# A change to a kernel

A Trainium2 kernel in raw Bass. Each change is traced through the code before it is run; then its result is given, and at the end why.

## The inputs

From the reference program:

~~~python
D_MODEL = 1024
BATCH = 1
SEQ = 512
DEPTH = 2
HEAD_DIM = 64
A_HEADS = 8
A_KV_HEADS = 2
B_HEADS = 8
B_KV_HEADS = 2
IDX_HEADS = 8
IDX_DIM = 64
WINDOW = 128
BLOCK = 128
TOPK_MAX = 256
ROPE_THETA = 10000.0
D_FF = ((-(-8 * D_MODEL // 3)) + 255) // 256 * 256
ALPHA = (2.0 * DEPTH) ** 0.25
BETA = (8.0 * DEPTH) ** -0.25
A_Q = A_HEADS * HEAD_DIM
A_KV = A_KV_HEADS * HEAD_DIM
B_Q = B_HEADS * HEAD_DIM
B_KV = B_KV_HEADS * HEAD_DIM
I_Q = IDX_HEADS * IDX_DIM
I_K = IDX_DIM
I_W = IDX_HEADS
_PIECES = [A_Q, A_KV, A_KV, B_Q, B_KV, B_KV, I_Q, I_K]
SPLITS = [int(v) for v in np.cumsum(_PIECES)]
D_IN = SPLITS[-1] + I_W
kernel_name = "hybrid_swa_sink_dsa_deepnorm_adaln"
_drawn_inputs = setup_inputs
def setup_inputs(seed: int = 0) -> dict:
    key = jax.random.key(seed)
    ks = jax.random.split(key, 20)
    f32 = jnp.float32
    nrm = lambda k, shape, s: jax.random.normal(k, shape, f32) * s
    x = nrm(ks[0], (BATCH, SEQ, D_MODEL), 1.0)
    c = nrm(ks[1], (BATCH, D_MODEL), 1.0)
    offset = jax.random.randint(ks[2], (BATCH, 1), 0, 1024, dtype=jnp.int32)
    positions = offset + jnp.arange(SEQ, dtype=jnp.int32)[None, :]
    w_ada = nrm(ks[3], (DEPTH, D_MODEL, 6 * D_MODEL), 0.5 * D_MODEL ** -0.5)
    b_ada = nrm(ks[4], (DEPTH, 6 * D_MODEL), 0.01)
    col_scale = np.ones((D_IN,), np.float32)
    col_scale[SPLITS[1]:SPLITS[2]] = BETA
    col_scale[SPLITS[4]:SPLITS[5]] = BETA
    w_in = nrm(ks[5], (DEPTH, D_MODEL, D_IN), D_MODEL ** -0.5) * jnp.asarray(col_scale)
    attn_sinks = nrm(ks[6], (DEPTH, A_HEADS), 1.0)
    g_a = 1.0 + nrm(ks[7], (DEPTH, A_Q), 0.02)
    g_b = 1.0 + nrm(ks[8], (DEPTH, B_Q), 0.02)
    w_o = nrm(ks[9], (DEPTH, A_Q + B_Q, D_MODEL), BETA * (A_Q + B_Q) ** -0.5)
    ln1_g = 1.0 + nrm(ks[10], (DEPTH, D_MODEL), 0.02)
    ln1_b = nrm(ks[11], (DEPTH, D_MODEL), 0.02)
    w_gate = nrm(ks[12], (DEPTH, D_MODEL, D_FF), D_MODEL ** -0.5)
    w_up = nrm(ks[13], (DEPTH, D_MODEL, D_FF), D_MODEL ** -0.5)
    w_down = nrm(ks[14], (DEPTH, D_FF, D_MODEL), BETA * D_FF ** -0.5)
    ln2_g = 1.0 + nrm(ks[15], (DEPTH, D_MODEL), 0.02)
    ln2_b = nrm(ks[16], (DEPTH, D_MODEL), 0.02)
    return {"x": x, "c": c, "positions": positions, "w_ada": w_ada, "b_ada": b_ada,
            "w_in": w_in, "attn_sinks": attn_sinks, "g_a": g_a, "g_b": g_b, "w_o": w_o,
            "ln1_g": ln1_g, "ln1_b": ln1_b, "w_gate": w_gate, "w_up": w_up, "w_down": w_down,
            "ln2_g": ln2_g, "ln2_b": ln2_b}
def setup_inputs(seed=0):
    import zlib
    import numpy as np
    out = dict(_drawn_inputs(seed))
    spreads = {}
    factors = {'attn_sinks': 4.013, 'g_a': 6.032, 'g_b': 5.72}
    for name, (base, spread) in spreads.items():
        noise = np.random.default_rng([zlib.crc32(name.encode()), seed]).standard_normal(out[name].shape)
        drawn = base * np.exp(spread * noise) if base else spread * noise
        out[name] = __import__('jax').numpy.asarray(drawn.astype(out[name].dtype))
    for name, factor in factors.items():
        out[name] = (out[name] * factor).astype(out[name].dtype)
    return out
~~~

## The kernel

This version passes the check below. Parts that the changes do not touch are left out, as marked.

~~~python
from contextlib import ExitStack
import numpy as np
import concourse.bass as bass
from concourse import mybir
F32 = mybir.dt.float32
F32R = mybir.dt.float32r
I32 = mybir.dt.int32
ALU = mybir.AluOpType
ACT = mybir.ActivationFunctionType
P = 128
D_MODEL, SEQ, DEPTH = 1024, 512, 2
HD = 64
# ... lines 13 to 20 left out
T = SEQ // P
KD = D_MODEL // P
HALF = D_MODEL // 2
FC = D_FF // P
FG = (12, FC - 12)
PW = 1024
CW = (512, 328, 512, 256, 512)
CK = (2, 2, 2, 4, 2)
CP = tuple(KD // k for k in CK)
C0P = tuple(sum(CP[:c]) for c in range(5))
WO_P = sum(CP)
GU_P = (WO_P + 8, WO_P + 8 + 2 * FG[0] + FG[0])
DN_P = (GU_P[0] + 2 * FG[0], GU_P[1] + 2 * FG[1])
NP = DN_P[1] + FG[1]
RING = 4
assert NP % RING == 0 and NP == 92 and D_MODEL == 1024 and SEQ == 512
PHASES = [(C0P[c], CP[c]) for c in range(5)] + [(WO_P, 4), (WO_P + 4, 4)]
for _g in range(2):
    PHASES += [(DN_P[_g], FG[_g] // 2), (DN_P[_g] + FG[_g] // 2, FG[_g] // 2)]
# ... lines 40 to 45 stand in the diff
SC_AT = (None, 0, 256, 640)
SC_W = 1152
P_RING = 4
QB_BANK = 5
# ... lines 50 to 76 left out
SUM_FIRST = ((1, 3, 5, 7), (8, 9, 10))
# ... lines 78 to 82 left out
def keys_of(unit):
    kind, t = unit
    lo = max(t - 1, 0) * P if kind == "A" else 0
    return lo, (t + 1) * P
def build_trunk(nc, x, c_col, positions, inv_freq, weights, w_ada, b_ada, b_gate, ln_col, ln_row, sinks, g_col, out):
    with ExitStack() as ctx:
        def sb(name, shape, dt=F32, on=ctx):
            return on.enter_context(nc.sbuf_tensor(name, shape, dt))
        def sem(name):
            return ctx.enter_context(nc.semaphore(name))
        bank = [ctx.enter_context(nc.psum_tensor(f"bank{i}", [P, 512], F32)) for i in range(8)]
        w_raw = sb("w_raw", [P, RING, PW])
# ... lines 95 to 100 stand in the diff
        ada_w = sb("ada_w", [P, RING, PW])
        ada_acc = sb("ada_acc", [P, 2, PW])
        gt_row = sb("gt_row", [P, D_MODEL])
        g_row = sb("g_row", [P, D_MODEL])
        b_row = sb("b_row", [P, D_MODEL])
# ... lines 106 to 149 left out
        first_ada += [queries[:, n * PW:(n + 1) * PW] for n in range(4)]
        first_ada += [keys[:, n * PW:(n + 1) * PW] for n in range(2)]
        first_ada += [pT[:, 2 * n:2 * n + 2, :].rearrange("p a s -> p (a s)") for n in range(2)]
        first_ada += [pq[:, 0, 2 * n:2 * n + 2, :].rearrange("p a s -> p (a s)") for n in range(2)]
        first_ada += [pk[:].rearrange("p t n -> p (t n)"), g_row[:]]
        with ExitStack() as ffn:
            gu_hi = sb("gu_hi", [P, FG[0], SEQ], F32R, on=ffn)
            gu_lo = sb("gu_lo", [P, FG[0], SEQ], F32R, on=ffn)
# ... lines 158 to 163 stand in the diff
        x_in = [sem(f"x_in{i}") for i in range(T)]
        small_in = sem("small_in")
        pos_in = sem("pos_in")
        row_in = sem("row_in")
# ... lines 168 to 172 left out
        hi_ready = sem("hi_ready")
        lo_ready = sem("lo_ready")
        piece_used = sem("piece_used")
# ... lines 176 to 214 left out
        z_done = sem("z_done")
        xhat_ready = sem("xhat_ready")
        affine_done = sem("affine_done")
        gate_read = sem("gate_read")
        gu_ready = sem("gu_ready")
        gu_hi_ready = sem("gu_hi_ready")
        gu_lo_ready = sem("gu_lo_ready")
        ada_used = sem("ada_used")
# ... lines 223 to 231 left out
        gate_in = [sem("gate_in0"), sem("gate_in1")]
        gt_spread = sem("gt_spread")
        gt_taken = sem("gt_taken")
# ... lines 235 to 240 stand in the diff
        def ring_place(n):
            return n if n < ASIDE[0] else n - len(ASIDE)
        def ring_lap(n):
            return (ring_place(n) - 2 * KD) // RING + 1
# ... lines 245 to 248 left out
        def converted(l, p):
            return l * NP + p + 1
        def used(l, p):
            return RING + l * NP + p + 1
# ... lines 253 to 256 left out
        def slot(l, p):
            return (l * NP + p) % RING
# ... lines 259 to 276 left out
        def at_tile(stage, t):
            return T * stage + t + 1
# ... lines 279 to 288 left out
        def at_z(l, q, t):
            return 24 * l + 4 * (q - WO0) + t + 1
        def rs_index(l, r):
            return 16 * l + r
        def qk_bank(c, t):
# ... lines 294 to 299 stand in the diff
            return bank[3 + n % 2] if n < QB_FREE else bank[(QB_BANK, 3, 4)[(n - QB_FREE) % 3]]
        def on_dve(u, h):
            return u >= 6 and h in DVE_HEADS
        dve_heads = 2 * len(DVE_HEADS)
        def wait_pT(eng, l, u, h):
            flat = [(a, b) for a in range(8) for b in range(HEADS) if (a, b) <= (u, h)]
            n_dve = sum(on_dve(a, b) for a, b in flat)
            if on_dve(u, h):
                eng.wait_ge(pT_dve, l * dve_heads + n_dve)
            else:
                eng.wait_ge(pT_act, l * (64 - dve_heads) + len(flat) - n_dve)
# ... lines 311 to 313 left out
        def rope_views(c, t):
            heads = (8, 4, 8, 2, 8)[c]
            v = pk[:, t, 0:heads * HD] if c in (1, 3) else pq[:, (c // 2) % 2, t, :]
            parts = scratch if c % 2 == 0 else gt_row
            return heads, [a.rearrange("p (h d) -> p h d", h=heads)
                           for a in (v, parts[:, 0:heads * HD], parts[:, 512:512 + heads * HD])]
        def rotate(engine, c, t, src=None):
# ... lines 321 to 331 left out
        block = ctx.enter_context(nc.Block())
# ... lines 333 to 359 left out
        def _(pool):
            fetched = [2 * KD]
            def ada_fetch(upto):
                while fetched[0] < upto:
                    n = fetched[0]
                    if n in ASIDE:
                        fetched[0] += 1
                        continue
                    pool.wait_ge(ada_used, ring_place(n) - RING + 1)
                    if n < 2 * KD + RING:
                        pool.wait_ge(mod_reduced, 2)
                    pool.dma_start(ada_w[:, n % RING, :], w_ada[n // KD, n % KD]).then_inc(ada_in[n % RING], 16)
                    fetched[0] += 1
# ... lines 373 to 398 left out
            def gained_low_half(l, j):
# ... lines 400 to 402 left out
                nc.gpsimd.tensor_tensor(w_lo[:, p % RING, :], w_raw[:, p % RING, :],
                                        w_hi[:, p % RING, :].bitcast(F32), ALU.subtract).then_inc(lo_ready, 1)
            def affine(stage, t):
                pool.wait_ge(row_in, 32 * stage)
                pool.wait_ge(x_transposed, at_tile(stage, t))
# ... lines 408 to 412 left out
                for half in range(2):
                    cols = slice(half * HALF, (half + 1) * HALF)
                    m = nc.gpsimd.tensor_tensor(xs[:, t, cols], xs[:, t, cols], b_row[:, cols], ALU.add)
                m.then_inc(affine_done, 1)
            def ln_rows(stage):
                if stage > 1:
# ... lines 419 to 424 stand in the diff
            nc.gpsimd.memset(ones[:], 1.0).then_inc(consts, 1)
            pool.wait_ge(pool_step, 3)
            nc.gpsimd.affine_select(out=ident[:], in_=ident[:], compare_op=ALU.not_equal, fill=1.0, base=0,
                                    pattern=[[-1, P]], channel_multiplier=1).then_inc(consts, 1)
            nc.gpsimd.affine_select(out=band[:, 0:P], in_=band[:, 0:P], compare_op=ALU.is_ge, fill=NEG, base=-1,
                                    pattern=[[1, P]], channel_multiplier=-1).then_inc(consts, 1)
            nc.gpsimd.affine_select(out=band[:, P:2 * P], in_=band[:, P:2 * P], compare_op=ALU.is_ge, fill=NEG,
                                    base=0, pattern=[[-1, P]], channel_multiplier=1).then_inc(consts, 1)
            summed = 0
            for g in range(2):
                first, total = SUM_FIRST[g][:2]
# ... lines 436 to 442 left out
            for l in range(DEPTH):
# ... lines 444 to 480 left out
                for i in range(64 + LAG_ROOT):
                    if i in ROPE_AT:
                        rope(l, 4, ROPE_AT.index(i))
                    if i == ROPE_AT[-1]:
                        pool.wait_ge(roped, at_roped(l, 4, T - 1))
                        pool.dma_start(scratch[:], b_gate[2 * l].to_broadcast([P, D_MODEL])).then_inc(gate_in[0], 16)
# ... lines 487 to 490 left out
                    if i in GAIN_AT:
                        gain(l, GAIN_AT.index(i))
                    if i in WO_AT:
                        gained_low_half(l, WO_AT.index(i))
                if l == 0:
                    ada_fetch(5 * KD + RING)
                ln_rows(2 * l + 1)
                for t in range(T):
# ... lines 499 to 511 stand in the diff
        @block.tensor
        def _(pe):
            nc.tensor.sem_inc(piece_used, RING)
            def wait_piece(l, p):
                pe.wait_ge(hi_ready, converted(l, p))
                pe.wait_ge(lo_ready, converted(l, p))
            def split_product(dst, a_hi, a_lo, b_hi, b_lo, first, last):
# ... lines 519 to 542 left out
            def first_mod(g, vector, first):
                if not vector:
                    pe.wait_ge(ada_summed, (3, 5)[g])
                part = ada_acc[:, g, :] if vector else first_ada[SUM_FIRST[g][1]]
# ... lines 547 to 577 left out
            def accumulate(l, q, j0, j1, a_hi, a_lo, nk, width, wait_tile, wait_rows=None):
                p0, n = PHASES[q]
                for j in range(j0, j1):
# ... lines 581 to 583 left out
                    for t in range(T):
                        if j == 0:
                            wait_tile(t)
                        rows = slice(t * P, (t + 1) * P)
# ... lines 588 to 811 left out
            def head_values(l, u, h):
                kind, t = UNITS[u]
                lo, hi = keys_of(UNITS[u])
# ... lines 815 to 834 left out
            def project_qb(l, t, j):
# ... lines 836 to 840 left out
                rows = slice(t * P, (t + 1) * P)
# ... lines 842 to 851 left out
            def out_first(l, t):
# ... lines 853 to 858 left out
                rows = slice(t * P, (t + 1) * P)
# ... lines 860 to 872 left out
            def attention(l):
                in_bank2 = ("chunk", 3)
                for i in range(64 + LAG_Y):
# ... lines 876 to 892 left out
                        out_first(l, WO0_ORDER[i - 64 - LAG_V])
                    if i in QB_AT:
                        transpose_q(l, 4, QB_AT.index(i), in_bank2)
                        in_bank2 = ("qb", QB_AT.index(i))
# ... lines 897 to 902 stand in the diff
                def first_product(j, half):
                    cols = slice(half * 256, (half + 1) * 256)
                    dst = bank[b0 + j][:, cols]
                    s = (s0 + j) % RING
                    def product_of(w_part, h_part, first=False, last=False):
                        for k in range(KD):
                            m = pe.matmul(dst, w_part[:, s, k * P:(k + 1) * P], h_part[:, k, cols],
                                          start=first and k == 0, stop=last and k == KD - 1)
                        return m
                    if half == 0:
                        pe.wait_ge(gate_read if j % 2 == 0 else gu_ready, gu_before(l, g) + j // 2 + 1)
                        pe.wait_ge(z_done, at_z(l, WO1, j))
                        pe.wait_ge(hi_ready, converted(l, GU_P[g] + j))
                    if j == 0:
                        pe.wait_ge(h_hi, at_tile(2 * l + 1, 2 * half + 1))
# ... lines 918 to 930 left out
                def product(j, cols):
                    s = (s0 + j) % RING
                    for k in range(KD):
                        w = slice(k * P, (k + 1) * P)
                        m = split_product(bank[b0 + j][:, cols], w_hi[:, s, w], w_lo[:, s, w],
                                          hT_hi[:, k, cols], hT_lo[:, k, cols], k == 0, k == KD - 1)
                    return m
# ... lines 938 to 961 left out
            def down(l, g, half):
                q = DN00 + 2 * g + half
                last = (g, half) == (1, 1)
# ... lines 965 to 1005 left out
            for l in range(DEPTH):
# ... lines 1007 to 1045 left out
                for t in range(T):
                    finish_tile(l, WO1, t, hT_hi, hT_lo, wait_wo1)
                    if t == 0:
                        pe.wait_ge(z_done, at_z(l, WO0, T - 1))
# ... lines 1050 to 1056 stand in the diff
        def _(act):
            conv = [0]
            def convert(l, upto):
                while conv[0] < min(l * NP + upto, DEPTH * NP):
                    p = conv[0]
                    if WO_P <= p % NP < WO_P + 8:
                        act.wait_ge(weight_gained, 8 * l + p % NP - WO_P + 1)
                    else:
                        act.wait_ge(raw_in[p % RING], 16 * (p // RING + 1))
                    act.wait_ge(piece_used, p + 1)
                    nc.scalar.activation(w_hi[:, p % RING, :], w_raw[:, p % RING, :], ACT.Copy).then_inc(hi_ready, 1)
                    conv[0] += 1
# ... lines 1069 to 1133 left out
            def relu(l, i, h):
                act.wait_ge(idx_scored, 24 * l + 8 * i + h + 1)
                part = index_bank(h)[:, 0:(IDX_TILES[i] + 1) * P]
                nc.scalar.activation(part, part, ACT.Relu).then_inc(relu_done, 1)
            def exponential(l, u, h):
                lo, hi = keys_of(UNITS[u])
# ... lines 1140 to 1144 left out
            def copy_p(l, u, h):
                lo, hi = keys_of(UNITS[u])
# ... lines 1147 to 1164 left out
            def split_y(l, u):
                kind, t = UNITS[u]
# ... lines 1167 to 1190 left out
            def feed(l, g):
                p0 = GU_P[g]
                f0 = gu_before(l, g)
                s0 = slot(l, p0)
                with act.Fori(0, FG[g] // 2) as i:
                    for f in range(2):
                        act.wait_ge(piece_used, i * 4 + used(l, p0 + 2 * f))
                        nc.scalar.activation(silu_g[:, f, :], bank[GU_BANK[g] + 2 * f][:], ACT.Silu)\
                            .then_inc(gate_read, 1)
                        for j in (2 * f + 4, 2 * f + 5):
                            s = (s0 + j) % RING
                            act.wait_ge(raw_in[s], i * 16 + 16 * ((l * NP + p0 + j) // RING + 1))
                            act.wait_ge(piece_used, i * 4 + (l * NP + p0 + j + 1))
                            nc.scalar.activation(w_hi[:, s, :], w_raw[:, s, :], ACT.Copy).then_inc(hi_ready, 1)
                        act.wait_ge(gu_ready, i * 2 + (f0 + f + 1 + 2))
# ... lines 1206 to 1211 stand in the diff
            for dst, src in ((modb[:], b_ada), (lnc[:], ln_col), (gcol[:], g_col)):
                act.dma_start(dst, src).then_inc(small_in, 16)
            act.dma_start(nsink[:], sinks.to_broadcast([P, DEPTH, HEADS])).then_inc(small_in, 16)
            act.wait_ge(c_in, 16)
            nc.scalar.activation(cc[:, 1, :], cc[:, 0, :], ACT.Silu).then_inc(rope_table, 1)
            nc.scalar.sem_inc(gate_read, 2)
# ... lines 1218 to 1229 left out
            for l in range(DEPTH):
# ... lines 1231 to 1268 left out
                convert(l, GU_P[0] + 3)
                for t in range(2, T):
                    build_h(2 * l + 1, t, 0, GU_P[0] + 4)
                feed(l, 0)
# ... lines 1273 to 1280 stand in the diff
                        build_h(2 * l + 2, t, 4, 0)
                    convert(l + 1, 3)
                    for t in range(2, T):
                        build_h(2 * l + 2, t, 4, 4)
            n = rs_index(DEPTH - 1, 12 + T - 1)
# ... lines 1286 to 1289 left out
        def _(dve):
            steps = [0]
            top_step = {t: 0 for t in IDX_TILES}
            conv = [0]
# ... lines 1294 to 1297 left out
            def convert(l, upto):
                while conv[0] < min(l * NP + upto, DEPTH * NP):
                    p = conv[0]
                    dve.wait_ge(hi_ready, p + 1)
                    if WO_P + 4 <= p % NP < WO_P + 8:
                        dve.wait_ge(weight_gained, 8 * l + p % NP - WO_P + 1)
                        dve.wait_ge(lo_ready, p)
                    nc.vector.tensor_tensor(w_lo[:, p % RING, :], w_raw[:, p % RING, :],
                                            w_hi[:, p % RING, :].bitcast(F32), ALU.subtract).then_inc(lo_ready, 1)
                    conv[0] += 1
# ... lines 1308 to 1313 left out
            def first_vector(g):
                for i, n in enumerate(VECTOR_FIRST[g]):
# ... lines 1316 to 1319 left out
                    for half in range(2):
                        cols = slice(half * HALF, (half + 1) * HALF)
                        done = 8 * g + 2 * i + half
# ... lines 1323 to 1652 left out
            def feed(l, g):
# ... lines 1654 to 1657 left out
                def low_half(i, j):
                    s = (s0 + j) % RING
                    dve.wait_ge(hi_ready, i * 4 + converted(l, p0 + j))
                    nc.vector.tensor_tensor(w_lo[:, s, :], w_raw[:, s, :], w_hi[:, s, :].bitcast(F32),
                                            ALU.subtract).then_inc(lo_ready, 1)
# ... lines 1663 to 1674 left out
                for i0, i1 in ((0, 1), (1, 5), (5, 6)) if with_ada else ((0, FG[g] // 2),):
                    with dve.Fori(i0, i1) as i:
                        for f in range(2):
# ... lines 1678 to 1687 left out
                            nc.vector.tensor_tensor(gu_lo[:, at, :], gu[:, f:f + 1, :],
                                                    gu_hi[:, at, :].bitcast(F32), ALU.subtract)\
                                .then_inc(gu_lo_ready, 1)
                            dve.wait_ge(gu_lo_ready, i * 2 + (f0 + f + 1))
                        if with_ada and i1 == 5:
                            dve.wait_ge(mod_reduced, i + 4)
                            for half in range(2):
                                nc.vector.tensor_reduce(mod_sum[:, 4 * half:4 * half + 4],
                                                        bank[2 + half][:].rearrange("p (k s) -> p k s", k=4),
                                                        mybir.AxisListType.X, ALU.add).then_inc(mod_summed, 1)
                            dve.wait_ge(mod_summed, i * 2)
                            nc.vector.tensor_tensor(mod[:, bass.ds(i + 4, 1), :], mod_sum[:].unsqueeze(1),
                                                    modb[:, bass.ds(i + 4, 1), :], ALU.add).then_inc(mod_taken, 1)
# ... lines 1701 to 1706 stand in the diff
            dve.wait_ge(rope_table, 1)
            first_vector(0)
            first_vector(1)
# ... lines 1710 to 1712 left out
            step(nc.vector.tensor_scalar(nsink[:], nsink[:], -1.0, None, ALU.mult))
# ... lines 1714 to 1723 left out
            for l in range(DEPTH):
# ... lines 1725 to 1775 left out
                convert(l, DN_P[0] + 5)
                take_gate(l, 1, 4)
                for t in range(2, T):
                    affine(2 * l + 1, t)
# ... lines 1780 to 1794 stand in the diff
                    residual(l, DN10, t, False)
                convert(l, NP)
                if l + 1 < DEPTH:
                    last_tiles(l, DN11, 4)
# ... lines 1799 to 1815 left out
    for half in range(2):
# ... lines 1817 to 1837 left out
def kernel(x, c, positions, w_ada, b_ada, w_in, attn_sinks, g_a, g_b, w_o,
# ... lines 1839 to 1850 left out
    rows = np.stack([np.stack([g, b]) for l in range(DEPTH)
                     for g, b in ((ln1_g[l], ln1_b[l]), (ln2_g[l], ln2_b[l]))])
    before = np.concatenate([np.stack([one, zero])[None], rows[:-1]])
# ... lines 1854 to 1877 left out
~~~

## The check

Each version is built for the chip and then run in the instruction-level simulator with its race detector on. The run must end, and the outputs must be finite and agree with the reference within bounds. A version can fail by a data race, a semaphore race, a deadlock, NaN or inf, wrong values, a read of memory that it has not written, or a refusal by the build. The simulator fills memory that was never written with NaN and refuses most reads of bytes that still belong to an earlier tile. The race detector takes semaphore waits and drains, with what follows from them, as order. Queue order serves between TensorE's matmuls and transposes, except in the row-tile case below; on another engine it does not order a compute instruction's write after an earlier compute instruction's read, whatever the distance. It also counts as data races, when nothing orders them, two engines on one PSUM bank and 32-partition quadrant, reads included; two matmuls from different row tiles of one tiling mode into one bank and quadrant; and two Pool instructions in which different Q7 cores both read or both write the same 16 partitions, the cores being counted from each operand's start partition. A wait on an engine's compute instruction covers its earlier compute instructions. Most reads of SBUF or PSUM bytes last written under another tensor's name are refused, padding included.

## Change 1, to the kernel above

~~~diff
--- before.py
+++ after.py
@@ -40,6 +40,24 @@
 WO0, WO1, DN00, DN01, DN10, DN11 = range(5, 11)
 BANKS = {0: 0, 1: 4, 2: 0, 3: 0, WO0: 0, WO1: 4, DN00: 0, DN01: 4, DN10: 4, DN11: 0}
 GU_BANK = (4, 0)
+SEVEN = (1,)
+SEVEN_F = FG[1]
+UNIT_ROWS = HALF
+COLS = SEQ // 2
+A_BANK, C_BANK, E_BANK = (0, 1), 2, 3
+def unit_order():
+    first = [("G1", 0), ("S2", 0), ("S3", 0), ("G2", 0), ("S1", 0), ("U2", 0)]
+    for f in range(SEVEN_F):
+        ahead = f + 1 < SEVEN_F
+        first += [("G1", f + 1)] if ahead else []
+        first += [("U2", f)] if f > 0 else []
+        first += [("S2", f + 1)] if ahead else []
+        first += [("S4", f)]
+        first += [("S3", f + 1), ("G2", f + 1), ("S1", f + 1)] if ahead else []
+    return first
+OWN_UNITS = [u for u in unit_order() if u[0] not in ("G2", "U2")]
+UNIT_SLOT = {"S2": (0, 0), "S4": (0, 1), "G1": (1, 0), "U2": (1, 1), "S3": (2, 0), "G2": (2, 1), "S1": (3, 0)}
+SUMS = ("S1", "S3", "S2", "S4")
 UNITS = [("A", t) for t in range(T)] + [("B", 0), ("B", 1), ("B", 3), ("B", 2)]
 IDX_TILES = (3, 2, 1)
 WO0_ORDER = (0, 3, 1, 2)
@@ -95,6 +113,16 @@
         w_hi = sb("w_hi", [P, RING, PW], F32R)
         w_lo = sb("w_lo", [P, RING, PW], F32R)
         xs = sb("xs", [P, T, D_MODEL])
+        with ExitStack() as behind:
+            hT_hi_raw = sb("hT_hi_raw", [P, KD, SEQ], on=behind)
+            hT_lo_raw = sb("hT_lo_raw", [P, KD, SEQ], on=behind)
+            t4_lo = sb("t4_lo", [P, KD // 2, COLS], F32R, on=behind)
+            sb("ada_slots", [P, RING - 1, PW], on=behind)
+            t4_hi = sb("t4_hi", [P, KD // 2, COLS], F32R, on=behind)
+            t2_hi = sb("t2_hi", [P, KD // 2, COLS], F32R, on=behind)
+            sb("second_acc_and_gate", [P, 2, PW], on=behind)
+            t1_hi = sb("t1_hi", [P, KD // 2, COLS], F32R, on=behind)
+            t1_lo = sb("t1_lo", [P, KD // 2, COLS], F32R, on=behind)
         hT_hi = sb("hT_hi", [P, KD, SEQ], F32R)
         hT_lo = sb("hT_lo", [P, KD, SEQ], F32R)
         scratch = sb("scratch", [P, PW])
@@ -158,6 +186,21 @@
             silu_g = sb("silu_g", [P, 2, SEQ], on=ffn)
             gu = sb("gu", [P, 2, SEQ], on=ffn)
             ztmp = sb("ztmp", [P, HALF], on=ffn)
+            with ExitStack() as unrounded:
+                t2_raw = sb("t2_raw", [P, PW], on=unrounded)
+            t2_lo = sb("t2_lo", [P, KD // 2, COLS], F32R, on=ffn)
+        def quarters(row):
+            return row.rearrange("p (k s) -> p k s", k=KD // 2)
+        t1_a, t1_b = quarters(g_row[:]), quarters(b_row[:])
+        t2_b, t4_b = quarters(t2_raw[:]), quarters(scratch[:])
+        b11 = (slice(0, KD // 2), slice(0, COLS))
+        b12 = (slice(0, KD // 2), slice(COLS, SEQ))
+        b21 = (slice(KD // 2, KD), slice(0, COLS))
+        b22 = (slice(KD // 2, KD), slice(COLS, SEQ))
+        sum_at = {"S1": (0, 0), "S3": (1, 0), "S4": (2, 0)}
+        silu_out, gu_out = silu_g[:, 0, :], gu[:, 0, :]
+        p1_copy, p167_copy = silu_g[:, 1, 0:COLS], silu_g[:, 1, COLS:SEQ]
+        p16_copy = [gu[:, 1, 0:COLS], gu[:, 1, COLS:SEQ]]
         raw_in = [sem(f"raw_in{i}") for i in range(RING)]
         ada_first_in = [sem(f"ada_first_in{i}") for i in range(2 * KD)]
         ada_in = [sem(f"ada_in{i}") for i in range(RING)]
@@ -235,6 +278,28 @@
         dve_step = sem("dve_step")
         rope_angle = sem("rope_angle")
         rope_table = sem("rope_table")
+        t_raw = sem("t_raw")
+        t_step = sem("t_step")
+        t_hi_ready = sem("t_hi_ready")
+        t_lo_ready = sem("t_lo_ready")
+        weights_summed = sem("weights_summed")
+        unit_hi = sem("unit_hi")
+        unit_lo = sem("unit_lo")
+        p1_done = sem("p1_done")
+        p2_done = sem("p2_done")
+        p3_done = sem("p3_done")
+        p4_done = sem("p4_done")
+        p5_done = sem("p5_done")
+        p6_done = sem("p6_done")
+        p7_done = sem("p7_done")
+        p1_taken = sem("p1_taken")
+        p16_taken = sem("p16_taken")
+        p167_taken = sem("p167_taken")
+        gate1_summed = sem("gate1_summed")
+        gate2_summed = sem("gate2_summed")
+        up2_summed = sem("up2_summed")
+        silu1_done = sem("silu1_done")
+        gu1_ready = sem("gu1_ready")
         def mod_column(g, k, n):
             b, at = (2 + k // 4, (k % 4) * P) if g == 0 else (6, k * 64)
             return bank[b][:, at:at + n]
@@ -294,6 +359,36 @@
             return {0: 4 + t, 2: (4, 6, 7, 4)[t], 4: 2}[c]
         def index_bank(h):
             return bank[4 + (h + 2) % 4]
+        def seven(l, g):
+            return g == 1 and l in SEVEN
+        def lap7(l):
+            return SEVEN.index(l)
+        def at_f(l, f):
+            return lap7(l) * SEVEN_F + f + 1
+        def at_own(l, kind, f):
+            return lap7(l) * len(OWN_UNITS) + OWN_UNITS.index((kind, f)) + 1
+        def at_sum(l, kind, f):
+            return lap7(l) * 4 * SEVEN_F + 4 * f + SUMS.index(kind) + 1
+        def gate_piece(f):
+            return GU_P[1] + 2 * f
+        def up_piece(f):
+            return GU_P[1] + 2 * f + 1
+        def unit_place(kind, f):
+            return (3, 1) if (kind, f) == ("S4", SEVEN_F - 1) else UNIT_SLOT[kind]
+        def unit_in(w, kind, f):
+            s, half = unit_place(kind, f)
+            s = (s + GU_P[1]) % RING
+            return w[:, s, half * UNIT_ROWS:(half + 1) * UNIT_ROWS]
+        def sum_row(kind, f):
+            return ada_w[:, SUMS.index(kind) if kind != "S4" else 2, (f % 2) * UNIT_ROWS:(f % 2 + 1) * UNIT_ROWS]
+        def unit_raw(l, kind, f):
+            if kind in ("S1", "S3", "S4"):
+                return sum_row(kind, f)
+            s = slot(l, up_piece(f) if kind == "U2" else gate_piece(f))
+            half = int(kind in ("G2", "U2"))
+            return w_raw[:, s, half * UNIT_ROWS:(half + 1) * UNIT_ROWS]
+        def raw_ready(eng, l, p):
+            eng.wait_ge(raw_in[slot(l, p)], 16 * ((l * NP + p) // RING + 1))
         def gu_before(l, g):
             return l * FC + g * FG[0]
         def s_bank(n):
@@ -419,6 +514,56 @@
                     pool.wait_ge(affine_done, at_tile(stage - 2, T - 1))
                 pool.dma_start(g_row[:], ln_row[stage - 1, 0:1, :].to_broadcast([P, D_MODEL])).then_inc(row_in, 16)
                 pool.dma_start(b_row[:], ln_row[stage - 1, 1:2, :].to_broadcast([P, D_MODEL])).then_inc(row_in, 16)
+            t_steps = [0]
+            def t_op(out, a, b, op):
+                t_steps[0] += 1
+                nc.gpsimd.tensor_tensor(out, a, b, op).then_inc(t_step, 1)
+                pool.wait_ge(t_step, t_steps[0])
+            def input_sums(l):
+                def hi(block):
+                    return hT_hi[(slice(None),) + block].bitcast(F32)
+                def lo(block):
+                    return hT_lo[(slice(None),) + block].bitcast(F32)
+                pool.wait_ge(piece_used, used(l, DN_P[0] - 1))
+                pool.wait_ge(affine_done, at_tile(2 * l, T - 1))
+                def own(x, block):
+                    return x[(slice(None),) + block]
+                t_op(t1_a, hi(b12), hi(b11), ALU.subtract)
+                t_op(t1_b, lo(b12), lo(b11), ALU.subtract)
+                t_op(t1_b, t1_a, t1_b, ALU.add)
+                t_op(t2_b, hi(b22), t1_b, ALU.subtract)
+                nc.gpsimd.tensor_tensor(t2_b, t2_b, lo(b22), ALU.add).then_inc(t_raw, 2)
+                pool.wait_ge(t_raw, 4 * lap7(l) + 2)
+                pool.wait_ge(gt_taken, 2 * l + 2)
+                t_op(t4_b, hi(b21), t2_b, ALU.subtract)
+                nc.gpsimd.tensor_tensor(t4_b, t4_b, lo(b21), ALU.add).then_inc(t_raw, 1)
+                t_op(own(hT_lo_raw, b12), lo(b22), lo(b12), ALU.subtract)
+                t_op(own(hT_hi_raw, b12), hi(b22), hi(b12), ALU.subtract)
+                nc.gpsimd.tensor_tensor(own(hT_lo_raw, b12), own(hT_hi_raw, b12), own(hT_lo_raw, b12), ALU.add)\
+                    .then_inc(t_raw, 1)
+            def weight_sums(l):
+                def free(kind, f):
+                    if f >= 2:
+                        pool.wait_ge(unit_lo, at_own(l, kind, f - 2))
+                for f in range(SEVEN_F):
+                    gate, up = w_raw[:, slot(l, gate_piece(f)), :], w_raw[:, slot(l, up_piece(f)), :]
+                    raw_ready(pool, l, up_piece(f))
+                    free("S1", f)
+                    nc.gpsimd.tensor_tensor(sum_row("S1", f), up[:, 0:HALF], up[:, HALF:PW], ALU.add)\
+                        .then_inc(weights_summed, 1)
+                    raw_ready(pool, l, gate_piece(f))
+                    free("S3", f)
+                    nc.gpsimd.tensor_tensor(sum_row("S3", f), gate[:, 0:HALF], up[:, 0:HALF], ALU.subtract)\
+                        .then_inc(weights_summed, 1)
+                    pool.wait_ge(unit_lo, at_own(l, "G1", f))
+                    pool.wait_ge(weights_summed, at_sum(l, "S3", f))
+                    nc.gpsimd.tensor_tensor(gate[:, 0:HALF], sum_row("S1", f), gate[:, 0:HALF], ALU.subtract)\
+                        .then_inc(weights_summed, 1)
+                    free("S4", f)
+                    pool.wait_ge(weights_summed, at_sum(l, "S2", f))
+                    nc.gpsimd.tensor_tensor(sum_row("S4", f), gate[:, HALF:PW], gate[:, 0:HALF], ALU.subtract)\
+                        .then_inc(weights_summed, 1)
+                pool.wait_ge(p5_done, at_f(l, SEVEN_F - 1))
             nc.gpsimd.memset(minus_half[:], -0.5).then_inc(pool_step, 1)
             nc.gpsimd.memset(ident[:], 0.0).then_inc(pool_step, 1)
             nc.gpsimd.memset(band[:], 0.0).then_inc(pool_step, 1)
@@ -499,13 +644,25 @@
                     rsqrt(l, 8 + t)
                 if l == 0:
                     base = 5 * KD + RING
-                    with pool.Fori(0, FG[0] // 2) as i:
+                    turns = FG[0] // 2 - int(0 in SEVEN)
+                    with pool.Fori(0, turns) as i:
                         for j in range(KD):
                             pool.wait_ge(ada_used, i * KD + (ring_place(base + j) - RING + 1))
                             pool.dma_start(ada_w[:, j % RING, :], w_ada[i + (base + j) // KD, (base + j) % KD])\
                                 .then_inc(ada_in[j % RING], 16)
-                    fetched[0] = base + KD * FG[0] // 2
-                    ada_fetch(6 * DEPTH * KD)
+                    fetched[0] = base + KD * turns
+                    if l not in SEVEN:
+                        ada_fetch(6 * DEPTH * KD)
+                if l in SEVEN:
+                    input_sums(l)
+                    if l == 0:
+                        ada_fetch(6 * DEPTH * KD - KD)
+                        pool.wait_ge(ada_used, ring_place(6 * DEPTH * KD - KD))
+                    weight_sums(l)
+                    if l == 0:
+                        pool.wait_ge(unit_lo, at_own(l, "S4", SEVEN_F - 1))
+                        pool.wait_ge(p4_done, at_f(l, SEVEN_F - 1))
+                        ada_fetch(6 * DEPTH * KD)
                 ln_rows(2 * l + 2)
                 for t in range(T if l + 1 < DEPTH else T - 1):
                     rsqrt(l, 12 + t)
@@ -897,6 +1054,90 @@
                     if (i - LAG_Y) % 8 == 7 and i > LAG_Y:
                         transpose_y(l, (i - LAG_Y) // 8, in_bank2)
                         in_bank2 = ("y", (i - LAG_Y) // 8)
+            def gate_up_seven(l):
+                parts = {"G1": (hT_hi, hT_lo, b11), "G2": (hT_hi, hT_lo, b21), "S4": (hT_hi, hT_lo, b22),
+                         "S3": (hT_hi, hT_lo, b12)}
+                rows = {"S1": (t1_hi, t1_lo), "S2": (t2_hi, t2_lo), "U2": (t4_hi, t4_lo)}
+                def product(dst, kind, f, first, last):
+                    if kind in rows:
+                        m_hi, m_lo = rows[kind]
+                    else:
+                        hi, lo, block = parts[kind]
+                        m_hi, m_lo = hi[(slice(None),) + block], lo[(slice(None),) + block]
+                    hi, lo = unit_in(w_hi, kind, f), unit_in(w_lo, kind, f)
+                    if kind == "G2":
+                        pe.wait_ge(hi_ready, converted(l, gate_piece(f)))
+                    elif kind == "U2":
+                        pe.wait_ge(hi_ready, converted(l, up_piece(f)))
+                    else:
+                        pe.wait_ge(unit_hi, at_own(l, kind, f))
+                    for k in range(KD // 2):
+                        w = hi[:, k * P:(k + 1) * P]
+                        pe.matmul(dst, w, m_hi[:, k, :], start=first and k == 0, stop=False,
+                                  skip_group_check=not first)
+                        pe.matmul(dst, w, m_lo[:, k, :], start=False, stop=False, skip_group_check=not first)
+                    if kind == "G2":
+                        pe.wait_ge(lo_ready, converted(l, gate_piece(f)))
+                    elif kind == "U2":
+                        pe.wait_ge(lo_ready, converted(l, up_piece(f)))
+                    else:
+                        pe.wait_ge(unit_lo, at_own(l, kind, f))
+                    for k in range(KD // 2):
+                        m = pe.matmul(dst, lo[:, k * P:(k + 1) * P], m_hi[:, k, :], start=False,
+                                      stop=last and k == KD // 2 - 1, skip_group_check=not first)
+                    return m
+                def a_sum(f):
+                    return bank[A_BANK[f % 2]][:, 0:COLS]
+                c_sum, e_sum = bank[C_BANK][:, 0:COLS], bank[E_BANK][:, 0:COLS]
+                def p1(f):
+                    if f >= 2:
+                        pe.wait_ge(gu1_ready, at_f(l, f - 2))
+                    product(a_sum(f), "G1", f, True, True).then_inc(p1_done, 1)
+                def p6(f):
+                    if f == 0:
+                        pe.wait_ge(t_lo_ready, 4 * lap7(l) + 2)
+                    pe.wait_ge(p1_taken, at_f(l, f))
+                    product(a_sum(f), "S2", f, False, True).then_inc(p6_done, 1)
+                def p7(f):
+                    if f == 0:
+                        pe.wait_ge(t_lo_ready, 4 * lap7(l) + 4)
+                    pe.wait_ge(p16_taken, at_f(l, f))
+                    product(a_sum(f), "S3", f, False, True).then_inc(p7_done, 1)
+                def p4(f):
+                    pe.wait_ge(p167_taken, at_f(l, f))
+                    product(a_sum(f), "U2", f, False, True).then_inc(p4_done, 1)
+                def p2(f):
+                    if f >= 1:
+                        pe.wait_ge(gate1_summed, at_f(l, f - 1))
+                    product(c_sum, "G2", f, True, True).then_inc(p2_done, 1)
+                def p5(f):
+                    if f >= 1:
+                        pe.wait_ge(gate2_summed, at_f(l, f - 1))
+                    product(e_sum, "S1", f, True, True).then_inc(p5_done, 1)
+                def p3(f):
+                    pe.wait_ge(up2_summed, at_f(l, f))
+                    product(e_sum, "S4", f, False, True).then_inc(p3_done, 1)
+                def slots_used(done, f, pieces):
+                    pe.wait_ge(done, at_f(l, f))
+                    nc.tensor.sem_inc(piece_used, pieces)
+                pe.wait_ge(z_done, at_z(l, DN00, T - 1))
+                for part in (p1, p2, p6, p5, p7):
+                    part(0)
+                for f in range(1, SEVEN_F):
+                    p1(f)
+                    p4(f - 1)
+                    p6(f)
+                    p3(f - 1)
+                    if f == SEVEN_F - 1:
+                        slots_used(p3_done, f - 1, 2 * SEVEN_F - 3)
+                    p7(f)
+                    p2(f)
+                    p5(f)
+                f = SEVEN_F - 1
+                p4(f)
+                slots_used(p4_done, f, 2)
+                p3(f)
+                slots_used(p3_done, f, 1)
             def gate_up(l, g):
                 s0 = slot(l, GU_P[g])
                 b0 = GU_BANK[g]
@@ -1050,7 +1291,10 @@
                     else:
                         transpose_x(2 * l + 1, t - 1, 0)
                 for g in range(2):
-                    gate_up(l, g)
+                    if seven(l, g):
+                        gate_up_seven(l)
+                    else:
+                        gate_up(l, g)
                     down(l, g, 0)
                     down(l, g, 1)
         @block.scalar
@@ -1206,6 +1450,91 @@
                         nc.scalar.activation(gu_hi[:, bass.ds(i * 2 + f, 1), :], gu[:, f:f + 1, :], ACT.Copy)\
                             .then_inc(gu_hi_ready, 1)
                 conv[0] += 4 * (FG[g] // 2)
+            def split_input(l, n):
+                hi, raw = ((t1_hi[:], t1_b), (t2_hi[:], t2_b), (t4_hi[:], t4_b),
+                           (hT_hi[(slice(None),) + b12], hT_lo_raw[(slice(None),) + b12]))[n]
+                act.wait_ge(t_raw, 4 * lap7(l) + (2, 2, 3, 4)[n])
+                if n == 1:
+                    act.wait_ge(gt_spread, 2 * l + 2)
+                elif n == 2 and l == 0:
+                    act.wait_ge(ada_used, ring_place(6 * DEPTH * KD - KD))
+                nc.scalar.activation(hi, raw, ACT.Copy).then_inc(t_hi_ready, 1)
+            def feed_seven(l):
+                def unit(kind, f):
+                    s, half = unit_place(kind, f)
+                    if kind in ("S1", "S3", "S2", "S4"):
+                        act.wait_ge(weights_summed, at_sum(l, kind, f))
+                    else:
+                        raw_ready(act, l, up_piece(f) if kind == "U2" else gate_piece(f))
+                    if f == 0:
+                        act.wait_ge(piece_used, used(l, GU_P[1] - RING + s))
+                    elif s == UNIT_SLOT[kind][0]:
+                        done = {"G1": p1_done, "G2": p2_done, "S4": p3_done, "U2": p4_done, "S1": p5_done,
+                                "S2": p6_done, "S3": p7_done}[kind]
+                        act.wait_ge(done, at_f(l, f - 1))
+                    nc.scalar.activation(unit_in(w_hi, kind, f), unit_raw(l, kind, f), ACT.Copy)\
+                        .then_inc(hi_ready if kind in ("G2", "U2") else unit_hi, 1)
+                def take_p1(f):
+                    act.wait_ge(p1_done, at_f(l, f))
+                    if f >= 1:
+                        act.wait_ge(gate1_summed, at_f(l, f - 1))
+                    nc.scalar.activation(p1_copy, bank[A_BANK[f % 2]][:, 0:COLS], ACT.Copy).then_inc(p1_taken, 1)
+                def take_p16(f):
+                    act.wait_ge(p6_done, at_f(l, f))
+                    if f >= 2:
+                        act.wait_ge(gate2_summed, at_f(l, f - 2))
+                    nc.scalar.activation(p16_copy[f % 2], bank[A_BANK[f % 2]][:, 0:COLS], ACT.Copy)\
+                        .then_inc(p16_taken, 1)
+                def take_p167(f):
+                    act.wait_ge(p7_done, at_f(l, f))
+                    if f >= 1:
+                        act.wait_ge(up2_summed, at_f(l, f - 1))
+                    nc.scalar.activation(p167_copy, bank[A_BANK[f % 2]][:, 0:COLS], ACT.Copy).then_inc(p167_taken, 1)
+                def silu_first(f):
+                    act.wait_ge(gate1_summed, at_f(l, f))
+                    nc.scalar.activation(silu_out[:, 0:COLS], silu_out[:, 0:COLS], ACT.Silu).then_inc(silu1_done, 1)
+                def silu_second(f):
+                    act.wait_ge(gate2_summed, at_f(l, f))
+                    nc.scalar.activation(silu_out[:, COLS:SEQ], silu_out[:, COLS:SEQ], ACT.Silu).then_inc(gate_read, 1)
+                def high_half(f):
+                    act.wait_ge(gu_ready, gu_before(l, 1) + f + 1 + 2)
+                    nc.scalar.activation(gu_hi[:, f, :], gu_out, ACT.Copy).then_inc(gu_hi_ready, 1)
+                for kind in ("G1", "S2", "S3", "G2", "S1", "U2"):
+                    unit(kind, 0)
+                take_p1(0)
+                unit("G1", 1)
+                silu_first(0)
+                take_p16(0)
+                unit("S2", 1)
+                unit("S4", 0)
+                take_p167(0)
+                unit("S3", 1)
+                unit("G2", 1)
+                for f in range(1, SEVEN_F):
+                    ahead = f + 1 < SEVEN_F
+                    unit("S1", f)
+                    take_p1(f)
+                    if ahead:
+                        unit("G1", f + 1)
+                    unit("U2", f)
+                    take_p16(f)
+                    if ahead:
+                        unit("S2", f + 1)
+                    unit("S4", f)
+                    silu_second(f - 1)
+                    take_p167(f)
+                    if ahead:
+                        unit("S3", f + 1)
+                    else:
+                        conv[0] += 2 * SEVEN_F
+                        convert(l, DN_P[1] + 1)
+                    high_half(f - 1)
+                    if ahead:
+                        unit("G2", f + 1)
+                    silu_first(f)
+                convert(l, DN_P[1] + 2)
+                silu_second(SEVEN_F - 1)
+                high_half(SEVEN_F - 1)
             act.dma_start(cc[:, 0, :], c_col).then_inc(c_in, 16)
             act.dma_start(angles[:, 0, 0:32], inv_freq.to_broadcast([P, 32])).then_inc(pos_in, 16)
             act.dma_start(angles[:, 0, 32:36].bitcast(I32), positions).then_inc(pos_in, 16)
@@ -1273,8 +1602,14 @@
                 act.wait_ge(h_lo, at_tile(2 * l + 1, T - 1))
                 act.wait_ge(h_hi, at_tile(2 * l + 1, T - 1))
                 act.dma_start(scratch[:], b_gate[2 * l + 1].to_broadcast([P, D_MODEL])).then_inc(gate_in[1], 16)
-                convert(l, GU_P[1] + 4)
-                feed(l, 1)
+                if l in SEVEN:
+                    for n, upto in enumerate((DN_P[0] + 8, DN_P[0] + 9, DN_P[0] + 10, GU_P[1])):
+                        convert(l, upto)
+                        split_input(l, (0, 1, 3, 2)[n])
+                    feed_seven(l)
+                else:
+                    convert(l, GU_P[1] + 4)
+                    feed(l, 1)
                 convert(l, NP)
                 if l + 1 < DEPTH:
                     for t in range(2):
@@ -1701,6 +2036,91 @@
                 if with_ada:
                     dve.wait_ge(mod_taken, ADA_COLUMNS)
                 conv[0] += 4 * (FG[g] // 2)
+            def split_input(l, n):
+                hi, lo, raw = ((t1_hi[:], t1_lo[:], t1_b), (t2_hi[:], t2_lo[:], t2_b), (t4_hi[:], t4_lo[:], t4_b),
+                               tuple(x[(slice(None),) + b12] for x in (hT_hi, hT_lo, hT_lo_raw)))[n]
+                dve.wait_ge(t_raw, 4 * lap7(l) + (2, 3, 3, 4)[n])
+                dve.wait_ge(t_hi_ready, 4 * lap7(l) + (1, 2, 4, 3)[n])
+                nc.vector.tensor_tensor(lo, raw, hi.bitcast(F32), ALU.subtract).then_inc(t_lo_ready, 1)
+            def unit(l, kind, f):
+                if kind == "G2":
+                    dve.wait_ge(hi_ready, converted(l, gate_piece(f)))
+                    dve.wait_ge(weights_summed, at_sum(l, "S4", f))
+                elif kind == "U2":
+                    dve.wait_ge(hi_ready, converted(l, up_piece(f)))
+                else:
+                    dve.wait_ge(unit_hi, at_own(l, kind, f))
+                nc.vector.tensor_tensor(unit_in(w_lo, kind, f), unit_raw(l, kind, f),
+                                        unit_in(w_hi, kind, f).bitcast(F32), ALU.subtract)\
+                    .then_inc(lo_ready if kind in ("G2", "U2") else unit_lo, 1)
+            def feed_seven(l):
+                def sum_gate1(f):
+                    dve.wait_ge(p2_done, at_f(l, f))
+                    dve.wait_ge(p1_taken, at_f(l, f))
+                    nc.vector.tensor_tensor(silu_out[:, 0:COLS], bank[C_BANK][:, 0:COLS],
+                                            p1_copy, ALU.add).then_inc(gate1_summed, 1)
+                def sum_gate2(f):
+                    dve.wait_ge(p3_done, at_f(l, f))
+                    dve.wait_ge(p16_taken, at_f(l, f))
+                    nc.vector.tensor_tensor(silu_out[:, COLS:SEQ], bank[E_BANK][:, 0:COLS],
+                                            p16_copy[f % 2], ALU.add).then_inc(gate2_summed, 1)
+                def sum_up2(f):
+                    dve.wait_ge(p5_done, at_f(l, f))
+                    dve.wait_ge(p167_taken, at_f(l, f))
+                    nc.vector.tensor_tensor(gu_out[:, COLS:SEQ], bank[E_BANK][:, 0:COLS],
+                                            p167_copy, ALU.add).then_inc(up2_summed, 1)
+                def multiply_first(f):
+                    dve.wait_ge(p4_done, at_f(l, f))
+                    dve.wait_ge(silu1_done, at_f(l, f))
+                    nc.vector.tensor_tensor(gu_out[:, 0:COLS], bank[A_BANK[f % 2]][:, 0:COLS], silu_out[:, 0:COLS],
+                                            ALU.mult).then_inc(gu1_ready, 1)
+                def multiply_second(f):
+                    dve.wait_ge(gate_read, gu_before(l, 1) + f + 1 + 2)
+                    dve.wait_ge(up2_summed, at_f(l, f))
+                    nc.vector.tensor_tensor(gu_out[:, COLS:SEQ], gu_out[:, COLS:SEQ], silu_out[:, COLS:SEQ],
+                                            ALU.mult).then_inc(gu_ready, 1)
+                def low_half(f):
+                    dve.wait_ge(gu_hi_ready, gu_before(l, 1) + f + 1)
+                    nc.vector.tensor_tensor(gu_lo[:, f, :], gu_out, gu_hi[:, f, :].bitcast(F32), ALU.subtract)\
+                        .then_inc(gu_lo_ready, 1)
+                    dve.wait_ge(gu_lo_ready, gu_before(l, 1) + f + 1)
+                unit(l, "S1", 0)
+                unit(l, "U2", 0)
+                unit(l, "G1", 1)
+                sum_gate1(0)
+                unit(l, "S2", 1)
+                unit(l, "S4", 0)
+                unit(l, "S3", 1)
+                unit(l, "G2", 1)
+                for f in range(1, SEVEN_F):
+                    ahead = f + 1 < SEVEN_F
+                    sum_up2(f - 1)
+                    unit(l, "S1", f)
+                    if ahead:
+                        unit(l, "G1", f + 1)
+                    multiply_first(f - 1)
+                    unit(l, "U2", f)
+                    if ahead:
+                        unit(l, "S2", f + 1)
+                    sum_gate2(f - 1)
+                    unit(l, "S4", f)
+                    multiply_second(f - 1)
+                    if ahead:
+                        unit(l, "S3", f + 1)
+                    sum_gate1(f)
+                    if ahead:
+                        unit(l, "G2", f + 1)
+                    else:
+                        conv[0] += 2 * SEVEN_F
+                        convert(l, DN_P[1] + 1)
+                    low_half(f - 1)
+                f = SEVEN_F - 1
+                sum_up2(f)
+                multiply_first(f)
+                sum_gate2(f)
+                convert(l, DN_P[1] + 2)
+                multiply_second(f)
+                low_half(f)
             nc.vector.sem_inc(gu_ready, 2)
             dve.wait_ge(consts, 4)
             nc.vector.sem_inc(ada_used, 2 * KD)
@@ -1780,15 +2200,27 @@
                     convert(l, DN_P[0] + 4 + t)
                 for half in range(2):
                     q = DN00 + half
-                    convert(l, PHASES[q][0] + PHASES[q][1] + (3, 2)[half])
+                    ahead = (3, 0 if l in SEVEN else 2)[half]
+                    convert(l, PHASES[q][0] + PHASES[q][1] + ahead)
+                    if l in SEVEN:
+                        for n in ((0, 1), (3, 2))[half]:
+                            split_input(l, n)
+                        if half == 1:
+                            for kind in ("G1", "S2", "S3", "G2"):
+                                unit(l, kind, 0)
                     for t in range(T):
                         residual(l, q, t, True)
                     if (l, half) == (0, 0):
                         ada_group(10)
-                convert(l, GU_P[1] + 4)
-                feed(l, 1)
+                if l in SEVEN:
+                    feed_seven(l)
+                else:
+                    convert(l, GU_P[1] + 4)
+                    feed(l, 1)
                 convert(l, DN_P[1] + 5)
                 if l == 0:
+                    if l in SEVEN:
+                        dve.wait_ge(p6_done, at_f(l, SEVEN_F - 1))
                     ada_group(11)
                 for t in range(T):
                     convert(l, DN_P[1] + 5 + t)
~~~

### Trace

1. Hunks in order.
- Constants: `SEVEN = (1,)`, `SEVEN_F = 10`, `COLS = 256`, banks 0/1, 2, 3, `UNIT_SLOT`, `SUMS`.
- SBUF: `behind` aliases over `hT_hi` onward; `t2_raw`, `t2_lo`; views of `g_row`, `b_row`, `scratch`, `silu_g`, `gu`.
- 22 new semaphores; index helpers.
- Pool: `input_sums`, `weight_sums`, called at l=1.
- PE: `gate_up_seven`, replacing `gate_up(1, 1)`.
- ACT: `split_input`, `feed_seven`, their calls.
- DVE: `split_input`, `unit`, `feed_seven`, their calls.

2. Constants. FC=22, WO_P=18, GU_P=(26,62), DN_P=(50,82), NP=92. At l=1, `lap7`=0. Gate piece 62+2f uses raw slot 2,0,2…; up piece 63+2f uses slot 3,1,3…. With 62%4=2, `unit_in` puts S2/S4 in slot 2, G1/U2 in 3, S3/G2 in 0, S1 in 1. For l=0, `turns` stays 6.

3. Aliases. Assuming stacked allocation, in 4 KiB units: `behind` holds 4+4+1+3+1+1+2+1+1 = 18. After it: `hT_hi` 4, `hT_lo` 4, `scratch` 1, `ada_w` 4, `ada_acc` 2, `gt_row`, `g_row`, `b_row` 1 each, also 18, so the peak does not rise. One line between `scratch` and `ada_w` is not printed; a tensor there would shift the map. Otherwise `t4_lo`=`scratch`, `t4_hi`=`ada_w[3]`, `t2_hi`=`ada_acc[0]`, `t1_hi`=`g_row`, `t1_lo`=`b_row`, and `t2_lo`=`t2_raw`. `sum_row` uses `ada_w` slots 0, 1, 2 only, clear of `t4_hi`. The only growth is 4 KiB for `t2_lo` in the `ffn` stack; the total cannot be formed.

4. Names. Is any byte read under a stale name? `t1_b` is written as `b_row`, read as `b_row` by ACT and DVE, then written as `t1_lo`. `t2_raw` and `scratch` go the same way. In block b12, Pool reads `lo(b12)` as `hT_lo` and writes `hT_lo_raw`; the second `t_op` does the same for hi; the last add reads both raw names after both writes. ACT n=3 writes `hT_hi` b12 and DVE writes `hT_lo` b12, so `down` is irrelevant and PE's S3 reads them under their own names. `ln_rows(4)` rewrites `g_row`/`b_row` by DMA after `pool.wait_ge(p5_done, 10)`, the last PE read of `t1_*`.

5. `t_raw` runs 2, 3, 4 and `t_hi_ready` counts n=0,1,3,2 as 1,2,3,4, matching DVE's `(1,2,4,3)[n]`. DVE n=0 overwrites `b_row`, last read by Pool's fourth `t_op`, covered by `t_raw>=2`. DVE n=1 overwrites `t2_raw`, read by Pool's `t4_b` op, hence `t_raw>=3`. ACT n=0 overwrites `g_row` after `t_raw>=2`. Pool's first writes wait `used(1,49)` (group 0 gate/up finished with `hT`) and `affine_done`=12. `gt_taken>=4` comes from `take_gate(l,1,4)`, ahead of DVE's `split_input`, so no cycle. `t_lo_ready` order 0,1,3,2: p6 waits 2, p7 waits 4, and p4, p5 follow them on PE.

6. Unit order. ACT issues G1_0,S2_0,S3_0,G2_0,S1_0,U2_0,G1_1,S2_1,S4_0,S3_1,G2_1, then S1_f,G1_{f+1},U2_f,S2_{f+1},S4_f,S3_{f+1},G2_{f+1}. DVE issues the same, and both match `unit_order`. G2_f and U2_f alternate, so `hi_ready` reaches 92+63+2f and 92+64+2f, equal to `converted`. Twenty increments match `conv[0] += 20`.

7. Raw refills. The SP lines are left out. The ring would be released through `lo_ready`: G2_f lo waits `weights_summed` S4_f, the last Pool read of the gate piece, and follows S2_f lo on DVE. U2_f lo needs ACT U2_f, issued after S1_f and S3_f, which waited for Pool's reads of the up piece. Deadlock? Pool's S1_{f+1} needs piece 65+2f, whose slot held 61+2f (U2_{f-1}), already released. G1_{f+1} needs G2_{f-1} lo, earlier. S2 in place waits `unit_lo` G1_f.

8. Sum rows. `free` waits unit lo of f-2 for the same half. S1_{f-2} is also read by Pool's S2_{f-2}, covered by the self-wait on `at_sum(S2)`.

9. Weight slots. For f=0, ACT waits `used(l, 58+s)`; piece 58 lies in slot 2, equal to (0+62)%4. S4_0 waits the same. For f≥1 the wait is the product f-1 of that kind. S4_9 goes to slot 1, half 1, with no wait of its own; earlier ACT waits on `used(61)` and `unit_hi` to DVE carry the order. `piece_used` before is 158; +17 after p3(8) gives 175, which convert p=174 (slot 2) needs, and slot 2's readers p6(9), p3(8) are complete. After p4(9), 177 frees slots 3 and 0; after p3(9), 178 frees slot 1. Does `convert(l, 84)` before `silu_second(9)` block? It needs 176 from p4(9), which waits `p167_taken` and U2_9's `hi_ready` and `lo_ready`, not `silu_second(9)`.

10. PSUM. p6, p7, p4 accumulate with `start=False` onto bank 0/1; no start matmul hits that bank in between, and the Trainium skill, PSUM — Partial Sum Buffer, says that hardware allows a synchronised read mid-group. Bank 2: p2(f) waits `gate1_summed` f-1. Bank 3: p3 waits `up2_summed`, p5(f) waits `gate2_summed` f-1. Entry waits `z_done` for DN00 (banks 0–3); `down(1,1,0)` uses banks 4–7. Each DVE op has at most one PSUM input.

11. SBUF reuse of `silu_out` and `gu_out` on DVE. `sum_gate1(f)` writes `silu_out[:, 0:COLS]`, last read by `multiply_first(f-1)` on DVE. Its waits are `p2_done` f and `p1_taken` f. Does either follow `gu1_ready` f-1? For f=1: p2(1) waits `hi_ready` G2_1, `lo_ready` G2_1 and `gate1_summed` 0. PE order is p1(1), p4(0), p6(1), p3(0), p7(1), p2(1). p7(1) waits `unit_lo` S3_1, issued on DVE before the loop. p6(1) waits S2_1, also earlier; p3(0) waits `up2_summed` 0 and S4_0, both before `multiply_first(0)`. So PE gives no cover at f=1.

12. Other cover for step 11. DVE between the two at f=1: unit U2_1, S2_2, `sum_gate2(0)`, unit S4_1, `multiply_second(0)`, S3_2. `multiply_second(0)` waits `gate_read` from ACT `silu_second(0)`, which waited `gate2_summed` 0. `sum_gate2(0)` is issued after `multiply_first(0)` on DVE, and a wait on it covers earlier ones. That closes it, for every f. Likewise `sum_gate2(f)` and `sum_up2(f)` follow `low_half(f-1)`'s self-wait on `gu_lo_ready`, which covers `multiply_second(f-1)` and ACT's `high_half`. In the loop `low_half(f-1)` ends trip f, and `sum_up2(f)` opens trip f+1.

13. Copies. `take_p1(f)` waits `gate1_summed` f-1, `take_p167` `up2_summed` f-1, `take_p16` f-2 with two buffers. `multiply_second(f)` needs `multiply_first` only for `gu_ready`, whose increment covers it. Cycle check at f=1: `sum_gate1(1)` needs p2(1), which needs `take_p16(1)`, issued on ACT before `high_half(0)`.

14. Algebra. With A11,A12 gate halves and A21,A22 up halves: S1=A21+A22, S2=S1−A11, S3=A11−A21, S4=A12−S2; T1=B12−B11, T2=B22−T1, T3=B22−B12. Code T4=B21−T2, the negated Winograd term, so up1=P1+P6+P7+A22·T4 is right. Gate1=P1+P2. Up2=P1+P6+P7+P5. Gate2=P1+P6+P5+P3, as bank 3 accumulates p5 then p3. All agree.

15. Weighing. No printed line shows a fault. The riskiest access is `sum_gate1(f)` overwriting `silu_out`, closed through `dve.wait_ge(gate_read, …)` in `multiply_second`. Open risks are SBUF space, the alias map and the SP refill waits, all unprinted. The forecast is a pass.

Verdict before the run: it passes the check (chance of passing: 66 in 100).

### Result

The version passed the check. It also gave the right result on a Trainium2 chip.

## Why change 1 passed

A near version failed with a data race:

~~~text
PsumBankConflict: PSUM bank conflict (core 0): DVE READ(bank3) and the earlier PE WRITE(bank3) both use PSUM bank 3, partitions 0-31, and nothing orders them: the earlier instruction is PE instruction #5255 and engine DVE is only synchronized with PE instructions through #5229.
Prior Instruction I-6245 :  PE Matmult out=[dt.float32@bank3_set+256:[[512, 128], [1, 256]]] in=[dt.float32r@t1_lo_set:[[1024, 128], [1, 256]], dt.float32r@w_hi_set+1024:[[4096, 128], [1, 128]]] start_tensor_calc=False stop_tensor_calc=False tile_size=(128, 128) tile_position=(0, 0) 
[cut]
~~~

From that version to this one:

~~~diff
--- before.py
+++ after.py
@@ -1089,8 +1089,5 @@
                 def a_sum(f):
                     return bank[A_BANK[f % 2]][:, 0:COLS]
-                def c_sum(f):
-                    return bank[C_BANK][:, (f % 2) * COLS:(f % 2 + 1) * COLS]
-                def e_sum(f):
-                    return bank[E_BANK][:, (f % 2) * COLS:(f % 2 + 1) * COLS]
+                c_sum, e_sum = bank[C_BANK][:, 0:COLS], bank[E_BANK][:, 0:COLS]
                 def p1(f):
                     if f >= 2:
@@ -1111,14 +1108,14 @@
                     product(a_sum(f), "U2", f, False, True).then_inc(p4_done, 1)
                 def p2(f):
-                    if f >= 2:
-                        pe.wait_ge(gate1_summed, at_f(l, f - 2))
-                    product(c_sum(f), "G2", f, True, True).then_inc(p2_done, 1)
+                    if f >= 1:
+                        pe.wait_ge(gate1_summed, at_f(l, f - 1))
+                    product(c_sum, "G2", f, True, True).then_inc(p2_done, 1)
                 def p5(f):
-                    if f >= 2:
-                        pe.wait_ge(gate2_summed, at_f(l, f - 2))
-                    product(e_sum(f), "S1", f, True, True).then_inc(p5_done, 1)
+                    if f >= 1:
+                        pe.wait_ge(gate2_summed, at_f(l, f - 1))
+                    product(e_sum, "S1", f, True, True).then_inc(p5_done, 1)
                 def p3(f):
                     pe.wait_ge(up2_summed, at_f(l, f))
-                    product(e_sum(f), "S4", f, False, True).then_inc(p3_done, 1)
+                    product(e_sum, "S4", f, False, True).then_inc(p3_done, 1)
                 def slots_used(done, f, pieces):
                     pe.wait_ge(done, at_f(l, f))
@@ -2061,15 +2058,15 @@
                     dve.wait_ge(p2_done, at_f(l, f))
                     dve.wait_ge(p1_taken, at_f(l, f))
-                    nc.vector.tensor_tensor(silu_out[:, 0:COLS], bank[C_BANK][:, (f % 2) * COLS:(f % 2 + 1) * COLS],
+                    nc.vector.tensor_tensor(silu_out[:, 0:COLS], bank[C_BANK][:, 0:COLS],
                                             p1_copy, ALU.add).then_inc(gate1_summed, 1)
                 def sum_gate2(f):
                     dve.wait_ge(p3_done, at_f(l, f))
                     dve.wait_ge(p16_taken, at_f(l, f))
-                    nc.vector.tensor_tensor(silu_out[:, COLS:SEQ], bank[E_BANK][:, (f % 2) * COLS:(f % 2 + 1) * COLS],
+                    nc.vector.tensor_tensor(silu_out[:, COLS:SEQ], bank[E_BANK][:, 0:COLS],
                                             p16_copy[f % 2], ALU.add).then_inc(gate2_summed, 1)
                 def sum_up2(f):
                     dve.wait_ge(p5_done, at_f(l, f))
                     dve.wait_ge(p167_taken, at_f(l, f))
-                    nc.vector.tensor_tensor(gu_out[:, COLS:SEQ], bank[E_BANK][:, (f % 2) * COLS:(f % 2 + 1) * COLS],
+                    nc.vector.tensor_tensor(gu_out[:, COLS:SEQ], bank[E_BANK][:, 0:COLS],
                                             p167_copy, ALU.add).then_inc(up2_summed, 1)
                 def multiply_first(f):
~~~

The tightest place is bank 3, which holds `p5` then `p3` and is read twice by DVE. The near version put chunk f in column half `f % 2` and waited only `pe.wait_ge(gate2_summed, at_f(l, f - 2))`. PE issues `p3(f - 1)` and then `p5(f)`, so `p5(f)` could write one half while `sum_gate2(f - 1)` read the other.

The message fits. The PE write is at `bank3_set+256` with `t1_lo` as moving operand, which only the "S1" product `p5` uses, for an odd f. The DVE reader is not named, but only `sum_gate2(f - 1)` fits: `sum_up2(f - 1)` comes before `p3(f - 1)` through `up2_summed`, and `sum_up2(f)` waits for `p5_done` of f.

The deciding rule is in the message and the check: two engines on one bank and quadrant need order, whatever the columns. The Trainium skill, PSUM — Partial Sum Buffer, agrees: disjoint columns still collide, raising `PSUM_COLLISION` and corrupting data.

This version uses `bank[E_BANK][:, 0:COLS]` and `pe.wait_ge(gate2_summed, at_f(l, f - 1))` in `p5`. With `up2_summed` in `p3`, and `p5_done` and `p3_done` on DVE, bank 3 alternates strictly. Bank 2 gets the same through `pe.wait_ge(gate1_summed, at_f(l, f - 1))` in `p2`; the old bank 2 form alone was not run.

The trace in hindsight. Step 10 decided it: "p5(f) waits `gate2_summed` f-1", with `p3` waiting `up2_summed` and `p2` waiting `gate1_summed` f-1. It did not say that column halves of one bank would also collide. Step 3 was false in one statement: lines 95 to 100 all stand in the diff, from `w_hi` to `scratch`, and `ada_w` is line 101, so no unprinted line stands between `scratch` and `ada_w`. Step 15 was then wrong to call the alias map unprinted; it rested on assumed stacked allocation alone. Step 5 was loose in saying that p5 follows both waits: `p5(0)` is issued before `p7(0)`, which does no harm because T1 needs only the wait in `p6`. Step 7 rested on the left-out SP refill waits. Step 5 leaned on `take_gate`, whose body is left out. The result settles those doubts: the kernel built within SBUF, no stale-name read was refused, and the refill ring neither raced nor deadlocked. The chip run also confirms step 14's algebra for these inputs.

To carry over. When matmul partial sums are reused across loop trips, check that each PE write into a PSUM bank waits for the last read of that bank by another engine. Alternating column halves of one bank and quadrant is not double buffering.
